# A change to a kernel

A Trainium2 kernel in Tile for eight cores. Each change is traced through the code before it is run; then its result is given, and at the end why.

## The reference

~~~python
import jax, jax.numpy as jnp
from jax import lax
import numpy as np
D_MODEL = 2048
BATCH = 1
SEQ = 1024
DEPTH = 1
GRID_W = 64
NA_HEADS = 8
NA_HEAD_DIM = 128
NA_WIDTH = NA_HEADS * NA_HEAD_DIM
NA_MAX_ROWS = 8
NA_COLS = 16
SG_GROUPS = 8
SG_GROUP_DIM = 128
SG_WIDTH = SG_GROUPS * SG_GROUP_DIM
SG_CHUNK = 128
SPLIT_WIDTHS = (NA_WIDTH, NA_WIDTH, NA_WIDTH, NA_WIDTH, SG_WIDTH, SG_WIDTH, SG_WIDTH, D_MODEL, D_MODEL)
N_IN = sum(SPLIT_WIDTHS)
SPLIT_POINTS = tuple(int(s) for s in np.cumsum(SPLIT_WIDTHS)[:-1])
RMS_EPS = 1e-6
LN_EPS = 1e-5
kernel_name = "hybrid_natten_gmlp_encoder"
def rms_norm(x, g):
    xf = x.astype(jnp.float32)
    y = xf * lax.rsqrt(jnp.mean(xf * xf, axis=-1, keepdims=True) + RMS_EPS)
    return (y * g.astype(jnp.float32)).astype(x.dtype)
def layer_norm(x, g, b):
    xf = x.astype(jnp.float32)
    mu = jnp.mean(xf, axis=-1, keepdims=True)
    xc = xf - mu
    var = jnp.mean(xc * xc, axis=-1, keepdims=True)
    y = xc * lax.rsqrt(var + LN_EPS) * g.astype(jnp.float32) + b.astype(jnp.float32)
    return y.astype(x.dtype)
def neighbourhood_attention(q, k, v, rpb, rows):
    kr = min(NA_MAX_ROWS, rows)
    col = jnp.arange(GRID_W)
    col_start = jnp.clip(col - NA_COLS // 2, 0, GRID_W - NA_COLS)
    col_idx = col_start[:, None] + jnp.arange(NA_COLS)[None, :]
    dc = col_idx - col[:, None] + (NA_COLS - 1)
    rpb_c = rpb[:, :, dc]
    scale = NA_HEAD_DIM ** -0.5
    b = q.shape[0]
    def one_row(r):
        rs = jnp.clip(r - kr // 2, 0, rows - kr)
        k_rows = lax.dynamic_slice_in_dim(k, rs, kr, axis=1)
        v_rows = lax.dynamic_slice_in_dim(v, rs, kr, axis=1)
        k_win = k_rows[:, :, col_idx]
        v_win = v_rows[:, :, col_idx]
        q_r = lax.dynamic_index_in_dim(q, r, axis=1, keepdims=False)
        dr = rs + jnp.arange(kr) - r + (NA_MAX_ROWS - 1)
        bias = rpb_c[:, dr].transpose(0, 2, 1, 3)
        s = jnp.einsum('bqhd,bkqchd->bhqkc', q_r, k_win).astype(jnp.float32) * scale
        s = s + bias[None].astype(jnp.float32)
        p = jax.nn.softmax(s.reshape(b, NA_HEADS, GRID_W, kr * NA_COLS), axis=-1)
        p = p.reshape(s.shape).astype(v.dtype)
        return jnp.einsum('bhqkc,bkqchd->bqhd', p, v_win)
    out = lax.map(one_row, jnp.arange(rows))
    return out.transpose(1, 0, 2, 3, 4)
def spatial_gating(u, v, ln_g, ln_b, w_s, b_s):
    b, t, _ = v.shape
    v = layer_norm(v, ln_g, ln_b)
    vc = v.reshape(b, t // SG_CHUNK, SG_CHUNK, SG_GROUPS, SG_GROUP_DIM)
    s = jnp.einsum('gst,bntgc->bnsgc', w_s, vc) + b_s.T[None, None, :, :, None]
    return u * s.reshape(b, t, SG_WIDTH)
def hybrid_layer(x, pre_g, post_g, w_in, rpb, ln_g, ln_b, w_s, b_s, w_pa, w_pb, w_out):
    b, t, _ = x.shape
    rows = t // GRID_W
    h = rms_norm(x, pre_g)
    proj = jnp.einsum('btd,dn->btn', h, w_in)
    q, k, v, z_a, u, vs, z_b, g_a, g_b = jnp.split(proj, SPLIT_POINTS, axis=-1)
    grid = (b, rows, GRID_W, NA_HEADS, NA_HEAD_DIM)
    y_a = neighbourhood_attention(q.reshape(grid), k.reshape(grid), v.reshape(grid), rpb, rows)
    y_a = y_a.reshape(b, t, NA_WIDTH) * jax.nn.silu(z_a)
    y_b = spatial_gating(u, vs, ln_g, ln_b, w_s, b_s) * jax.nn.silu(z_b)
    merged = (jax.nn.sigmoid(g_a) * jnp.einsum('btc,cd->btd', y_a, w_pa)
              + jax.nn.sigmoid(g_b) * jnp.einsum('btc,cd->btd', y_b, w_pb))
    out = jnp.einsum('btd,de->bte', merged, w_out)
    return x + rms_norm(out, post_g)
def setup_float32(seed: int = 0) -> dict:
    key = jax.random.key(0)
    ks = jax.random.split(key, 14)
    f32 = jnp.float32
    n = lambda k, shape: jax.random.normal(k, shape, f32)
    return {
        "x": n(ks[0], (BATCH, SEQ, D_MODEL)),
        "pre_norm_g": 1.0 + 0.02 * n(ks[1], (DEPTH, D_MODEL)),
        "post_norm_g": 1.0 + 0.02 * n(ks[2], (DEPTH, D_MODEL)),
        "w_in": n(ks[3], (DEPTH, D_MODEL, N_IN)) * D_MODEL ** -0.5,
        "na_rpb": 0.1 * n(ks[4], (DEPTH, NA_HEADS, 2 * NA_MAX_ROWS - 1, 2 * NA_COLS - 1)),
        "sg_ln_g": 1.0 + 0.02 * n(ks[5], (DEPTH, SG_WIDTH)),
        "sg_ln_b": 0.02 * n(ks[6], (DEPTH, SG_WIDTH)),
        "sg_w": n(ks[7], (DEPTH, SG_GROUPS, SG_CHUNK, SG_CHUNK)) * SG_CHUNK ** -0.5,
        "sg_b": 1.0 + 0.02 * n(ks[8], (DEPTH, SG_GROUPS, SG_CHUNK)),
        "w_proj_a": n(ks[9], (DEPTH, NA_WIDTH, D_MODEL)) * NA_WIDTH ** -0.5,
        "w_proj_b": n(ks[10], (DEPTH, SG_WIDTH, D_MODEL)) * SG_WIDTH ** -0.5,
        "w_out": n(ks[11], (DEPTH, D_MODEL, D_MODEL)) * D_MODEL ** -0.5,
    }
def reference_float32(x, pre_norm_g, post_norm_g, w_in, na_rpb, sg_ln_g, sg_ln_b, sg_w, sg_b,
              w_proj_a, w_proj_b, w_out):
    for l in range(DEPTH):
        x = hybrid_layer(x, pre_norm_g[l], post_norm_g[l], w_in[l], na_rpb[l], sg_ln_g[l],
                         sg_ln_b[l], sg_w[l], sg_b[l], w_proj_a[l], w_proj_b[l], w_out[l])
    return x
_first_inputs = setup_float32
def setup_float32(seed=0):
    import zlib
    import numpy as np
    out = dict(_first_inputs(seed))
    spreads = {}
    factors = {'post_norm_g': 31.014,
     'na_rpb': 107.651,
     'sg_ln_g': 95.514,
     'sg_ln_b': 92.795,
     'sg_b': 109.005,
     'w_proj_a': 3.451}
    for name, (base, spread) in spreads.items():
        noise = np.random.default_rng([zlib.crc32(name.encode()), seed]).standard_normal(out[name].shape)
        drawn = base * np.exp(spread * noise) if base else spread * noise
        out[name] = __import__('jax').numpy.asarray(drawn.astype(out[name].dtype))
    for name, factor in factors.items():
        out[name] = (out[name] * factor).astype(out[name].dtype)
    return out
_narrow_inputs = setup_float32
def setup_float32(seed=0):
    out = dict(_narrow_inputs(seed))
    wider = {'post_norm_g': 3.11, 'sg_ln_g': 4.63, 'sg_ln_b': 4.63, 'sg_b': 4.63}
    for name, times in wider.items():
        mean = out[name].mean()
        out[name] = (mean + times * (out[name] - mean)).astype(out[name].dtype)
    return out
_drawn_inputs = setup_float32
def setup_float32(seed=0):
    import zlib
    import numpy as np
    out = dict(_drawn_inputs(seed))
    spreads = {}
    factors = {}
    for name, (base, spread) in spreads.items():
        noise = np.random.default_rng([zlib.crc32(name.encode()), seed]).standard_normal(out[name].shape)
        drawn = base * np.exp(spread * noise) if base else spread * noise
        out[name] = __import__('jax').numpy.asarray(drawn.astype(out[name].dtype))
    for name, factor in factors.items():
        out[name] = (out[name] * factor).astype(out[name].dtype)
    return out
def setup_inputs():
    return {k: jnp.asarray(v).astype(jnp.bfloat16) for k, v in setup_float32(0).items()}
def reference(**inputs):
    out = reference_float32(**{k: v.astype(jnp.float32) for k, v in inputs.items()})
    return jax.tree.map(lambda v: v.astype(jnp.bfloat16), out)
~~~

## The kernel

This version passes the check below.

~~~python
from concourse import bass, mybir
F32 = mybir.dt.float32
BF = mybir.dt.bfloat16
ALU = mybir.AluOpType
ACT = mybir.ActivationFunctionType
AX = mybir.AxisListType
GROUPS = [list(range(8))]
NEG = -1.0e30
REST = {mybir.EngineType.PE, mybir.EngineType.DVE, mybir.EngineType.Activation, mybir.EngineType.Pool}
ALL8 = ("core_a", "core_b", "hbm")
def input_shard_spec():
    return {
        "post_norm_g": (None, ALL8),
        "na_rpb": (None, ALL8, None, None),
        "sg_ln_g": (None, ALL8),
        "sg_ln_b": (None, ALL8),
        "sg_w": (None, ALL8, None, None),
        "sg_b": (None, ALL8, None),
        "w_proj_a": (None, None, ALL8),
        "w_proj_b": (None, None, ALL8),
        "w_out": (None, None, ALL8),
    }
def kernel(tc, ins, outs):
    nc = tc.nc
    V, S, P, T, D = nc.vector, nc.scalar, nc.gpsimd, nc.tensor, nc.sync
    out = outs[0][0]
    x = ins["x"][0]
    w_in = ins["w_in"][0]
    pid = D.partition_id()
    from contextlib import ExitStack
    with ExitStack() as es:
        es.enter_context(tc.manual_schedule(engines={mybir.EngineType.SP}))
        cst = es.enter_context(tc.sbuf_pool(name="cst", bufs=1))
        wts = es.enter_context(tc.sbuf_pool(name="wts", bufs=1))
        act = es.enter_context(tc.sbuf_pool(name="act", bufs=1))
        shr = es.enter_context(tc.sbuf_pool(name="shr", bufs=1))
        hT = [shr.tile([128, 4096], BF, name=f"hT{p}", tag=f"hm{p}") for p in range(4)]
        rsr = shr.tile([128, 8, 129], F32, name="rsr")
        sta = shr.tile([128, 8, 8, 6], F32, name="sta")
        ya = [shr.tile([128, 8, 512], BF, name=f"ya{h}") for h in range(2)]
        yb = [shr.tile([128, 8, 512], BF, name=f"yb{h}") for h in range(2)]
        def hblk(k, t0, n):
            if k < 4:
                v = hT[0][:, 2048 * (k // 2):2048 * (k // 2) + 2048].rearrange("p (r f) -> p r f", r=8)
                return v[:, t0:t0 + n, 128 * (k % 2):128 * (k % 2) + 128]
            v = hT[k // 4][:].rearrange("p (r f) -> p r f", r=8)
            return v[:, t0:t0 + n, 128 * (k % 4):128 * (k % 4) + 128]
        shared1 = [t[:] for t in hT] + [rsr[:], sta[:]] + [t[:] for t in ya + yb]
        scr = nc.dram_tensor("rpb_rows", [66, 465], BF)
        with tc.collective(replica_groups=GROUPS, shared_outs=shared1, sems=11) as cc:
            sem = list(cc.sems)
            def gather(dst, src, i, pat):
                inc = cc.remote_dma_broadcast_einops(dst, src, remote_sem=sem[i], repeat=pat)
                cc.wait_inc(sem[i], inc, acquire=[dst])
            PIECES = [(0, 2), (2, 2), (4, 4), (8, 4), (12, 4)]
            with tc.psum_pool(name="ps0", bufs=1) as ps0, tc.manual_schedule(engines=REST):
                pida = S.partition_id()
                st = act.tile([16, 128], BF, name="st", tag="ptb", bufs=2)
                S.dma_start(out=st[:], in_=ins["pre_norm_g"][0].rearrange("(a b) -> a b", b=128))
                xo = act.tile([128, 2048], BF, name="xo", tag="xr", bufs=2)
                for a, b in ((0, 512), (512, 1024), (1024, 2048)):
                    D.dma_start(out=xo[:, a:b], in_=x[bass.ds(pid * 128, 128), a:b])
                w1 = [wts.tile([128, 4, 4, 128], BF, name=f"w1_{p}", tag=f"w1_{p}") for p in range(4)]
                def load_w1(k0, n, eng=D, pid=pid):
                    rows = w_in[128 * k0:128 * (k0 + n), :]
                    w = w1[k0 // 4][:, k0 % 4:k0 % 4 + n]
                    eng.dma_start(out=w[:, :, 3, :],
                                  in_=rows[:, bass.ds(pid * 128 + 5120, 128)].rearrange("(k p) n -> p k n", p=128))
                    if n == 2:
                        for k in range(2):
                            eng.dma_start(out=w[:, k, 0:3, :],
                                          in_=rows[128 * k:128 * k + 128, bass.ds(pid * 128, 3072)].rearrange(
                                              "p (s n) -> p s n", n=1024)[:, :, 0:128])
                    else:
                        for i in (2, 0, 1):
                            eng.dma_start(out=w[:, :, i, :],
                                          in_=rows[:, bass.ds(pid * 128 + 1024 * i, 128)].rearrange("(k p) n -> p k n", p=128))
                ident = cst.tile([128, 128], BF, name="ident")
                P.memset(ident[:], 0.0)
                P.affine_select(out=ident[:], in_=ident[:], pattern=[[-1, 128]], compare_op=ALU.not_equal,
                                fill=1.0, base=0, channel_multiplier=1)
                zero = act.tile([128, 512], BF, name="zero", tag="pr", bufs=2)
                V.memset(zero[:], 0.0)
                ones = cst.tile([128, 128], BF, name="ones")
                V.memset(ones[:], 1.0)
                eps = cst.tile([128, 1], F32, name="eps")
                V.memset(eps[:], 1e-6)
                j1 = cst.tile([128, 1], F32, name="j1")
                S.activation(j1[:], eps[:], ACT.Sqrt)
                load_w1(0, 2, S, pida)
                load_w1(2, 2, S, pida)
                mhalf = cst.tile([128, 8], F32, name="mhalf")
                V.memset(mhalf[:], -0.5)
                gT = cst.tile([128, 17], F32, name="gT")
                wT = cst.tile([128, 128], BF, name="wT")
                Tc = cst.tile([128, 128], F32, name="Tc")
                warm = ps0.tile([128, 512], F32, name="warm")
                def spin(n):
                    for _ in range(n):
                        T.matmul(warm[:], lhsT=zero[:, 0:128], rhs=zero[:], start=True, stop=True)
                spin(6)
                stp = ps0.tile([128, 16], BF, name="stp")
                T.transpose(stp[:], st[:], ident[0:16, 0:16])
                V.tensor_copy(gT[:, 0:16], stp[:])
                sq = act.tile([128, 2048], BF, name="sq", tag="ot", bufs=2)
                ss = act.tile([128, 4], F32, name="ss")
                for i in range(3):
                    S.activation(sq[:, 512 * i:512 * i + 512], xo[:, 512 * i:512 * i + 512], ACT.Square,
                                 accum_out=ss[:, i:i + 1])
                ms = act.tile([128, 2], F32, name="ms")
                rmsg = act.tile([128, 129], F32, name="rmsg", tag="os", bufs=4)
                dg = act.tile([128, 2, 128], BF, name="dg", tag="pn", bufs=2)
                def stats():
                    V.tensor_tensor_reduce(out=sq[:, 1536:2048], in0=xo[:, 1536:2048], in1=xo[:, 1536:2048], scale=1.0,
                                           scalar=0.0, op0=ALU.mult, op1=ALU.add, accum_out=ss[:, 3:4])
                    V.tensor_reduce(ms[:, 0:1], ss[:], AX.X, ALU.add)
                    S.activation(ms[:, 1:2], ms[:, 0:1], ACT.Sqrt, scale=1.0 / 2048, bias=eps[:])
                    V.reciprocal(rmsg[:, 128:129], ms[:, 1:2])
                    V.tensor_scalar(dg[:, 0, :], ident[:], rmsg[:, 128:129], None, ALU.mult)
                    V.scalar_tensor_tensor(dg[:, 1, :], ident[:], rmsg[:, 128:129], dg[:, 0, :], ALU.mult, ALU.subtract)
                for i, (k0, n) in enumerate(PIECES):
                    if i == 4:
                        stats()
                    tp = ps0.tile([128, 4, 128], BF, name="tp", bufs=3)
                    for b in range(n):
                        T.transpose(tp[:, b, :], xo[:, 128 * (k0 + b):128 * (k0 + b) + 128], ident[:])
                    h_ = act.tile([128, n, 128], BF, name=f"hs{i}", tag=f"hs{i}")
                    V.tensor_tensor(h_[:], tp[:, 0:n, :], gT[:, k0:k0 + n].unsqueeze(2).to_broadcast([128, n, 128]),
                                    ALU.mult)
                    dst = hT[0][:, 2048 * i:2048 * i + 2048] if i < 2 else hT[i - 1][:]
                    gather(dst.rearrange("p (r f) -> p r f", r=8), h_[:].rearrange("p a b -> p (a b)"), i,
                           "R p f -> S p R f")
                    if i in (1, 3, 4):
                        spin((0, 1, 0, 1, 3)[i])
                    if 1 <= i < 4:
                        nk, nn = PIECES[i + 1]
                        P.memset(w1[nk // 4][0:1, 0:1, :, 0:1], 0.0)
                        load_w1(nk, nn)
                rsp = ps0.tile([128, 128], F32, name="rsp")
                for i in range(2):
                    T.matmul(rsp[:], lhsT=ones[:], rhs=dg[:, i, :], start=(i == 0), stop=(i == 1))
                V.tensor_copy(rmsg[:, 0:128], rsp[:])
                gather(rsr[:], rmsg[:], 9, "R p f -> S p R f")
                wsg = cst.tile([128, 128], BF, name="wsg")
                P.dma_start(out=wsg[:], in_=ins["sg_w"][0, 0])
                bb = cst.tile([128, 128], BF, name="bb")
                P.dma_start(out=bb[:], in_=ins["sg_ln_b"][0].partition_broadcast(128))
                bsg = cst.tile([1, 128], BF, name="bsg")
                P.dma_start(out=bsg[:], in_=ins["sg_b"][0])
                P.dma_start(out=scr[:, :], in_=ins["na_rpb"][0, 0].flatten().partition_broadcast(66))
                pg = cst.tile([128, 256], BF, name="pg")
                P.dma_start(out=pg[:], in_=ins["post_norm_g"][0].partition_broadcast(128))
                lg = cst.tile([128, 1], BF, name="lg")
                P.dma_start(out=lg[:], in_=ins["sg_ln_g"][0].rearrange("(p o) -> p o", o=1))
                G = cst.tile([128, 14, 64], BF, name="G")
                for h in range(2):
                    P.dma_start(out=G[64 * h:64 * h + 64],
                                in_=bass.AP(scr[:, :].tensor, 465 + (1 - h) * 31 + 15, [[464, 64], [31, 14], [1, 64]]))
                Gi = cst.tile([128, 10, 64], BF, name="Gi")
                msk = cst.tile([128, 64], BF, name="msk")
                P.memset(msk[:], 0.0)
                for h in range(2):
                    r = slice(64 * h, 64 * h + 64)
                    P.affine_select(out=msk[r, 0:48], in_=msk[r, 0:48], pattern=[[1, 48]], compare_op=ALU.is_ge,
                                    fill=NEG, base=8, channel_multiplier=-1)
                    P.affine_select(out=msk[r, 16:64], in_=msk[r, 16:64], pattern=[[-1, 48]], compare_op=ALU.is_ge,
                                    fill=NEG, base=7 - 16, channel_multiplier=1)
                V.tensor_tensor(G[:], G[:], msk[:].unsqueeze(1).to_broadcast([128, 14, 64]), ALU.add)
                V.tensor_copy(Gi[:], G[:, 2:12, :])
                V.memset(Gi[0:64, 8:10, :], NEG)
                V.memset(Gi[64:128, 0:1, :], NEG)
                V.memset(Gi[64:128, 9:10, :], NEG)
                V.tensor_copy(gT[:, 16:17], lg[:])
            qT = act.tile([128, 1024], BF, name="qT")
            kT = act.tile([128, 1024], BF, name="kT")
            vv = act.tile([128, 8, 128], BF, name="vv")
            vsf = act.tile([128, 8, 128], F32, name="vsf", tag="vsf")
            stl = act.tile([128, 8, 6], F32, name="stl")
            with tc.psum_pool(name="ps1", bufs=1, reuse_waits="tile") as ps1:
                pv = [ps1.tile([128, 2, 256], F32, name=f"pv{i}") for i in range(4)]
                pq = [ps1.tile([128, 512], F32, name=f"pq{h}") for h in range(2)]
                pk = [ps1.tile([128, 512], F32, name=f"pk{h}") for h in range(2)]
                for k0, n in PIECES:
                    for t in range(8):
                        for k in range(k0, k0 + n):
                            T.matmul(pv[t // 2][:, t % 2, :], lhsT=hblk(k, t, 1)[:, 0, :],
                                     rhs=w1[k // 4][:, k % 4, 2:4, :],
                                     start=(k == 0 and t % 2 == 0), stop=(k == 15),
                                     skip_group_check=True)
                    for s, dst in ((0, pq), (1, pk)):
                        for h in range(2):
                            for k in range(k0, k0 + n):
                                T.matmul(dst[h][:].rearrange("p (a n) -> p a n", a=4), lhsT=w1[k // 4][:, k % 4, s, :],
                                         rhs=hblk(k, 4 * h, 4), start=(k == 0), stop=(k == 15))
                for i in range(4):
                    for j in range(2):
                        t = 2 * i + j
                        S.mul(vv[:, t, :], pv[i][:, j, 0:128], rsr[:, t, 128:129])
                        V.bn_stats(stl[:, t, :], pv[i][:, j, 128:256])
                    S.copy(vsf[:, 2 * i:2 * i + 2, :], pv[i][:, :, 128:256])
                gather(sta[:].rearrange("p a b c -> p a (b c)"), stl[:].rearrange("p b c -> p (b c)"), 4 + 6, "R p f -> S p R f")
                for h in range(2):
                    c = slice(512 * h, 512 * h + 512)
                    V.scalar_tensor_tensor(qT[:, c].rearrange("p (a n) -> p a n", a=4),
                                           pq[h][:].rearrange("p (a n) -> p a n", a=4), 128 ** -0.5,
                                           rsr[:, 4 * h:4 * h + 4, 0:128], ALU.mult, ALU.mult)
                    V.tensor_tensor(kT[:, c].rearrange("p (a n) -> p a n", a=4),
                                    pk[h][:].rearrange("p (a n) -> p a n", a=4),
                                    rsr[:, 4 * h:4 * h + 4, 0:128], ALU.mult)
            wz = []
            for p in range(4):
                w = wts.tile([128, 4, 3, 128], BF, name=f"wz_{p}", tag=f"wz_{p}")
                rows = w_in[512 * p:512 * p + 512, :]
                for i, s in enumerate((3, 6, 4)):
                    D.dma_start(
                        out=w[:, :, i, :],
                        in_=rows[:, bass.ds(pid * 128 + 1024 * s, 128)].rearrange("(k p) n -> p k n", p=128),
                    )
                wz.append(w)
            wpa = wts.tile([128, 8, 256], BF, name="wpa")
            D.dma_start(out=wpa[:], in_=ins["w_proj_a"][0].rearrange("(k p) n -> p k n", p=128))
            wpb = wts.tile([128, 8, 256], BF, name="wpb")
            D.dma_start(out=wpb[:], in_=ins["w_proj_b"][0].rearrange("(k p) n -> p k n", p=128))
            ps2 = es.enter_context(tc.psum_pool(name="ps2", bufs=1, reuse_waits="tile"))
            def acc_tile():
                return ps2.tile([128, 512], F32, name="acc", tag="acc", bufs=4)
            def proj_in(w, i, width, h):
                ps = acc_tile()
                for k in range(16):
                    p, b = k // 4, k % 4
                    lhsT = w[p][:, b, i, :] if width == 1 else w[p][:, b, 128 * i:128 * i + 128]
                    T.matmul(ps[:].rearrange("p (a n) -> p a n", a=4), lhsT=lhsT, rhs=hblk(k, 4 * h, 4),
                             start=(k == 0), stop=(k == 15))
                return ps
            z2a = act.tile([128, 1024], F32, name="z2a", tag="z2a")
            z2b = act.tile([128, 1024], F32, name="z2b")
            uz = act.tile([128, 1024], F32, name="uz")
            def rsv(h):
                return rsr[:, 4 * h:4 * h + 4, 0:128]
            def r4(ap):
                return ap.rearrange("p (a n) -> p a n", a=4)
            def silu2(dst, ps, h):
                c = slice(512 * h, 512 * h + 512)
                V.tensor_tensor(r4(dst[:, c]), r4(ps[:]), rsv(h), ALU.mult)
                th = act.tile([128, 512], F32, name="th", tag="th", bufs=2)
                S.activation(th[:], dst[:, c], ACT.Tanh, scale=0.5)
                V.scalar_tensor_tensor(dst[:, c], th[:], 1.0, dst[:, c], ALU.add, ALU.mult)
            def attention(j):
                if j < 2:
                    k0, nb, tab = 0, 4, G[:, (6 if j == 0 else 4):(14 if j == 0 else 12), :]
                elif j < 6:
                    k0, nb, tab = j - 2, 5, Gi[:]
                else:
                    k0, nb, tab = 4, 4, G[:, (2 if j == 6 else 0):(10 if j == 6 else 8), :]
                n = 128 * nb
                sp = ps2.tile([128, 640], F32, name="sp")
                T.matmul(sp[:, 0:512], lhsT=qT[:, 128 * j:128 * j + 128], rhs=kT[:, 128 * k0:128 * k0 + 512],
                         start=True, stop=True)
                if nb == 5:
                    T.matmul(sp[:, 512:640], lhsT=qT[:, 128 * j:128 * j + 128],
                             rhs=kT[:, 128 * k0 + 512:128 * k0 + 640], start=True, stop=True)
                sb = act.tile([128, 640], F32, name="sb", tag="sb", bufs=2)
                mx = act.tile([128, 4], F32, name="mx", tag="mx", bufs=2)
                V.tensor_tensor_reduce(out=sb[:, 0:n], in0=sp[:, 0:n], in1=tab.rearrange("p a b -> p (a b)"),
                                       scale=1.0, scalar=-3.0e38, op0=ALU.add, op1=ALU.max,
                                       accum_out=mx[:, 0:1])
                V.tensor_scalar(mx[:, 1:2], mx[:, 0:1], -1.0, None, ALU.mult)
                pr = act.tile([128, 640], BF, name="pr", tag="pr", bufs=2)
                S.activation(pr[:, 0:n], sb[:, 0:n], ACT.Exp, bias=mx[:, 1:2], accum_out=mx[:, 2:3])
                V.reciprocal(mx[:, 3:4], mx[:, 2:3])
                pn = act.tile([128, 640], BF, name="pn", tag="pn", bufs=2)
                V.tensor_scalar(pn[:, 0:n], pr[:, 0:n], mx[:, 3:4], None, ALU.mult)
                pt = ps2.tile([128, 640], BF, name="pt")
                for b in range(nb):
                    T.transpose(pt[:, 128 * b:128 * b + 128], pn[:, 128 * b:128 * b + 128], ident[:])
                ptb = act.tile([128, 640], BF, name="ptb", tag="ptb", bufs=2)
                S.copy(ptb[:, 0:n], pt[:, 0:n])
                return k0, nb, ptb
            zas = [proj_in(wz, 0, 1, h) for h in range(2)]
            for h in range(2):
                silu2(z2a, zas[h], h)
            for h in range(2):
                op = ps2.tile([128, 512], F32, name="op")
                for jj in range(4):
                    k0, nb, ptb = attention(4 * h + jj)
                    for b in range(nb):
                        T.matmul(op[:, 128 * jj:128 * jj + 128], lhsT=vv[:, k0 + b, :],
                                 rhs=ptb[:, 128 * b:128 * b + 128], start=(b == 0), stop=(b == nb - 1))
                yo = act.tile([128, 512], BF, name=f"yao{h}", tag=f"hs{1 + h}")
                V.scalar_tensor_tensor(yo[:], op[:], 0.5, z2a[:, 512 * h:512 * h + 512], ALU.mult, ALU.mult)
                gather(ya[h][:], yo[:], 5 + h, "R p f -> S p R f")
            wtp = ps2.tile([128, 128], BF, name="wtp", tag="pt")
            T.transpose(wtp[:], wsg[:], ident[:])
            V.tensor_copy(wT[:], wtp[:])
            tps = ps2.tile([128, 128], F32, name="tps", tag="op")
            T.matmul(tps[:], lhsT=bb[:], rhs=wT[:], start=True, stop=False)
            T.matmul(tps[:], lhsT=ones[0:1, :], rhs=bsg[:], start=False, stop=True)
            V.tensor_copy(Tc[:], tps[:])
            mv = act.tile([128, 8, 2], F32, name="mv")
            for t in range(8):
                tmp = act.tile([128, 8, 6], F32, name="tmp", tag="tmp", bufs=2)
                V.tensor_copy(tmp[:], sta[:, :, t, :])
                V.bn_aggr(mv[:, t, :], tmp[:].rearrange("p a b -> p (a b)"))
            ve = act.tile([128, 8], F32, name="ve")
            rcol = rsr[:, :, 128]
            V.tensor_tensor(ve[:], mv[:, :, 1], rcol, ALU.mult)
            V.tensor_tensor(ve[:], ve[:], rcol, ALU.mult)
            V.tensor_scalar(ve[:], ve[:], 1e-5, None, ALU.add)
            rl = act.tile([128, 8], F32, name="rl")
            P.tensor_tensor(rl[:], ve[:], mhalf[:], ALU.pow)
            V.tensor_tensor(rl[:], rl[:], rcol, ALU.mult)
            vn = act.tile([128, 8, 128], BF, name="vn")
            for t in range(8):
                V.tensor_scalar(vn[:, t, :], vsf[:, t, :], mv[:, t, 0:1], rl[:, t:t + 1], ALU.subtract, ALU.mult)
            zbs = [proj_in(wz, 1, 1, h) for h in range(2)]
            for h in range(2):
                silu2(z2b, zbs[h], h)
                P.tensor_tensor(r4(z2b[:, 512 * h:512 * h + 512]), r4(z2b[:, 512 * h:512 * h + 512]), rsv(h), ALU.mult)
            us = [proj_in(wz, 2, 1, h) for h in range(2)]
            for h in range(2):
                c = slice(512 * h, 512 * h + 512)
                V.scalar_tensor_tensor(uz[:, c], us[h][:], 0.5, z2b[:, c], ALU.mult, ALU.mult)
            for h in range(2):
                c = slice(512 * h, 512 * h + 512)
                gps = ps2.tile([128, 4, 128], F32, name="op", tag="op")
                for t in range(4):
                    T.matmul(gps[:, t, :], lhsT=vn[:, 4 * h + t, :], rhs=wT[:], start=True, stop=True)
                sgv = act.tile([128, 4, 128], F32, name="sgv", tag="th", bufs=2)
                V.scalar_tensor_tensor(sgv[:], gps[:], gT[:, 16:17],
                                       Tc[:].unsqueeze(1).to_broadcast([128, 4, 128]), ALU.mult, ALU.add)
                yo = act.tile([128, 512], BF, name=f"ybo{h}", tag=f"hs{3 + h}")
                V.tensor_tensor(yo[:], sgv[:].rearrange("p a b -> p (a b)"), uz[:, c], ALU.mult)
                gather(yb[h][:], yo[:], 7 + h, "R p f -> S p R f")
            wg = []
            for p in range(4):
                w = wts.tile([128, 4, 512], BF, name=f"wg_{p}", tag=f"w1_{p}")
                rows = w_in[512 * p:512 * p + 512, :]
                for i in range(2):
                    D.dma_start(
                        out=w[:, :, 256 * i:256 * i + 256],
                        in_=rows[:, bass.ds(pid * 256 + 7168 + 2048 * i, 256)].rearrange("(k p) n -> p k n", p=128),
                    )
                wg.append(w)
            sig = {}
            for h in range(2):
                sg4 = act.tile([128, 4, 512], BF, name=f"sig{h}", tag="z2a" if h == 0 else "vsf")
                for i in range(4):
                    ps = proj_in(wg, i, 2, h)
                    th = act.tile([128, 512], F32, name="th", tag="th", bufs=2)
                    V.tensor_tensor(r4(th[:]), r4(ps[:]), rsv(h), ALU.mult)
                    S.activation(th[:], th[:], ACT.Tanh, scale=0.5)
                    V.tensor_scalar(sg4[:, i, :], th[:], 1.0, 0.5, ALU.add, ALU.mult)
                    sig[i, h] = sg4[:, i, :]
            wo = []
            for p in range(4):
                w = wts.tile([128, 4, 256], BF, name=f"wo_{p}", tag=f"wz_{p}")
                D.dma_start(out=w[:], in_=ins["w_out"][0][512 * p:512 * p + 512, :].rearrange("(k p) n -> p k n", p=128))
                wo.append(w)
        mg = [[shr.tile([128, 8, 512], BF, name=f"mg{h}{b}", tag=f"hm{2 * h + b}") for b in range(2)] for h in range(2)]
        og = [shr.tile([128, 8, 129], F32, name=f"og{n}") for n in range(8)]
        shared2 = [mg[h][b][:] for h in range(2) for b in range(2)] + [t[:] for t in og]
        with tc.collective(replica_groups=GROUPS, shared_outs=shared2, sems=12) as cc:
            sem = list(cc.sems)
            def gather2(dst, src, i, pat):
                inc = cc.remote_dma_broadcast_einops(dst, src, remote_sem=sem[i], repeat=pat)
                cc.wait_inc(sem[i], inc, acquire=[dst])
            xt = []
            for n in range(8):
                if n < 2:
                    t = act.tile([128, 2048], BF, name=f"x{n}", tag="xr", bufs=2)
                elif n < 4:
                    t = act.tile([128, 2048], BF, name=f"x{n}", tag="z2b" if n == 2 else "uz")
                else:
                    t = wts.tile([128, 2048], BF, name=f"x{n}", tag=f"w1_{n - 4}")
                D.dma_start(out=t[:], in_=x[128 * n:128 * n + 128, :])
                xt.append(t)
            def evict(n, po):
                os_ = act.tile([128, 129], F32, name=f"os{n}", tag="os", bufs=4)
                junk = act.tile([128, 256], BF, name="junk", tag="pr", bufs=2)
                S.activation(junk[:], po[:], ACT.Square, accum_out=os_[:, 128:129])
                V.tensor_tensor(os_[:, 0:128].bitcast(BF), po[:], pg[:], ALU.mult)
                gather2(og[n][:], os_[:], 4 + n, "R p f -> S p R f")
            sms = {}
            def stat(n):
                sm = act.tile([128, 3], F32, name="sm", tag="sm", bufs=4)
                V.tensor_reduce(sm[:, 0:1], og[n][:, :, 128], AX.X, ALU.add)
                S.activation(sm[:, 1:2], sm[:, 0:1], ACT.Sqrt, scale=1.0 / 2048, bias=eps[:])
                sms[n] = sm
            def scale(n, pieces):
                sm = sms[n]
                V.reciprocal(sm[:, 2:3], sm[:, 1:2])
                ot = (act.tile([128, 8, 256], BF, name="ot", tag="ot", bufs=2) if n % 4 < 2 else
                      act.tile([128, 8, 256], BF, name="ot", tag="z2a" if n % 4 == 2 else "vsf"))
                o = og[n][:, :, 0:128].bitcast(BF)
                for a, b, e in pieces:
                    if e == "S":
                        S.mul(ot[:, a:b, :], o[:, a:b, :], sm[:, 2:3])
                    else:
                        V.tensor_scalar(ot[:, a:b, :], o[:, a:b, :], sm[:, 2:3], None, ALU.mult)
                return ot
            def add(n, ot, pieces):
                xv = xt[n][:].rearrange("p (r e) -> p r e", r=8)
                for a, b in pieces:
                    V.tensor_tensor(ot[:, a:b, :], ot[:, a:b, :], xv[:, a:b, :], ALU.add)
                    D.dma_start(out=out[128 * n:128 * n + 128, 256 * a:256 * b],
                                in_=ot[:, a:b, :].rearrange("p r e -> p (r e)"))
            ots = {}
            def step(n):
                if 0 <= n - 3 < 8:
                    stat(n - 3)
                    ots[n - 3] = scale(n - 3, [(0, 6, "S"), (6, 8, "V")] if n < 9 else
                                       [(0, 4, "S"), (4, 8, "V")] if n == 9 else [(0, 3, "S"), (3, 8, "V")])
                if 0 <= n - 4 < 7:
                    add(n - 4, ots[n - 4], [(4, 8), (0, 4)])
            with tc.manual_schedule(engines=REST):
                for h in range(2):
                    for b in range(2):
                        pa = acc_tile()
                        for r in range(8):
                            T.matmul(pa[:], lhsT=wpa[:, r, 128 * b:128 * b + 128], rhs=ya[h][:, r, :],
                                     start=(r == 0), stop=(r == 7))
                        m1 = act.tile([128, 512], F32, name="m1", tag="th", bufs=2)
                        V.tensor_tensor(m1[:], pa[:], sig[b, h], ALU.mult)
                        pb = acc_tile()
                        for r in range(8):
                            T.matmul(pb[:], lhsT=wpb[:, r, 128 * b:128 * b + 128], rhs=yb[h][:, r, :],
                                     start=(r == 0), stop=(r == 7))
                        m2 = act.tile([128, 512], F32, name="m2", tag="sb", bufs=2)
                        V.tensor_tensor(m2[:], pb[:], sig[2 + b, h], ALU.mult)
                        mo = act.tile([128, 512], BF, name=f"mo{h}{b}", tag=f"hs{1 + 2 * h + b}")
                        V.tensor_tensor(mo[:], m1[:], m2[:], ALU.add)
                        gather2(mg[h][b][:], mo[:], 2 * h + b, "R p f -> S p R f")
                junk0 = act.tile([128, 1], F32, name="junk0")
                S.activation(junk0[:], sig[3, 1][:, 0:1], ACT.Sqrt)
                for n in range(8):
                    h, i = n // 4, n % 4
                    po = ps2.tile([128, 256], F32, name="acc", tag="acc", bufs=4)
                    for b in range(2):
                        for r in range(8):
                            kb = 2 * r + b
                            T.matmul(po[:], lhsT=mg[h][b][:, r, 128 * i:128 * i + 128], rhs=wo[kb // 4][:, kb % 4, :],
                                     start=(b == 0 and r == 0), stop=(b == 1 and r == 7))
                    evict(n, po)
                    step(n)
                for n in range(8, 11):
                    step(n)
                add(7, ots[7], [(0, 3), (3, 8)])
~~~

## The check

Each version is built for the chip and then run in the instruction-level simulator with its race detector on. The run must end, and the outputs must be finite and agree with the reference within bounds. A version can fail by a data race, a semaphore race, a deadlock, NaN or inf, wrong values, a read of memory that it has not written, or a refusal by the build. The simulator fills memory that was never written with NaN and refuses most reads of bytes that still belong to an earlier tile. Tile gives a tile its slot at its first write; tiles of one tag take their slots in the order in which the code first writes them, while other ready work may be reordered; a deadlock over slots is found when the kernel is built. The race detector takes semaphore waits and drains, with what follows from them, as order. Queue order serves between TensorE's matmuls and transposes, except in the row-tile case below; on another engine it does not order a compute instruction's write after an earlier compute instruction's read, whatever the distance. It also counts as data races, when nothing orders them, two engines on one PSUM bank and 32-partition quadrant, reads included; two matmuls from different row tiles of one tiling mode into one bank and quadrant; and two Pool instructions in which different Q7 cores both read or both write the same 16 partitions, the cores being counted from each operand's start partition. A wait on an engine's compute instruction covers its earlier compute instructions. Most reads of SBUF or PSUM bytes last written under another tensor's name are refused, padding included.

## Change 1, to the kernel above

~~~diff
--- before.py
+++ after.py
@@ -39,20 +39,21 @@
         sta = shr.tile([128, 8, 8, 6], F32, name="sta")
         ya = [shr.tile([128, 8, 512], BF, name=f"ya{h}") for h in range(2)]
         yb = [shr.tile([128, 8, 512], BF, name=f"yb{h}") for h in range(2)]
+        PIECES = [(0, 1), (1, 1), (2, 2), (4, 4), (8, 4), (12, 4)]
+        def hpiece(i):
+            k0, n = PIECES[i]
+            return hT[k0 // 4][:, 1024 * (k0 % 4):1024 * (k0 % 4 + n)].rearrange("p (r f) -> p r f", r=8)
         def hblk(k, t0, n):
-            if k < 4:
-                v = hT[0][:, 2048 * (k // 2):2048 * (k // 2) + 2048].rearrange("p (r f) -> p r f", r=8)
-                return v[:, t0:t0 + n, 128 * (k % 2):128 * (k % 2) + 128]
-            v = hT[k // 4][:].rearrange("p (r f) -> p r f", r=8)
-            return v[:, t0:t0 + n, 128 * (k % 4):128 * (k % 4) + 128]
+            i = max(j for j in range(6) if PIECES[j][0] <= k)
+            c = 128 * (k - PIECES[i][0])
+            return hpiece(i)[:, t0:t0 + n, c:c + 128]
         shared1 = [t[:] for t in hT] + [rsr[:], sta[:]] + [t[:] for t in ya + yb]
         scr = nc.dram_tensor("rpb_rows", [66, 465], BF)
-        with tc.collective(replica_groups=GROUPS, shared_outs=shared1, sems=11) as cc:
+        with tc.collective(replica_groups=GROUPS, shared_outs=shared1, sems=12) as cc:
             sem = list(cc.sems)
             def gather(dst, src, i, pat):
                 inc = cc.remote_dma_broadcast_einops(dst, src, remote_sem=sem[i], repeat=pat)
                 cc.wait_inc(sem[i], inc, acquire=[dst])
-            PIECES = [(0, 2), (2, 2), (4, 4), (8, 4), (12, 4)]
             with tc.psum_pool(name="ps0", bufs=1) as ps0, tc.manual_schedule(engines=REST):
                 pida = S.partition_id()
                 st = act.tile([16, 128], BF, name="st", tag="ptb", bufs=2)
@@ -66,8 +67,8 @@
                     w = w1[k0 // 4][:, k0 % 4:k0 % 4 + n]
                     eng.dma_start(out=w[:, :, 3, :],
                                   in_=rows[:, bass.ds(pid * 128 + 5120, 128)].rearrange("(k p) n -> p k n", p=128))
-                    if n == 2:
-                        for k in range(2):
+                    if n <= 2:
+                        for k in range(n):
                             eng.dma_start(out=w[:, k, 0:3, :],
                                           in_=rows[128 * k:128 * k + 128, bass.ds(pid * 128, 3072)].rearrange(
                                               "p (s n) -> p s n", n=1024)[:, :, 0:128])
@@ -87,7 +88,8 @@
                 V.memset(eps[:], 1e-6)
                 j1 = cst.tile([128, 1], F32, name="j1")
                 S.activation(j1[:], eps[:], ACT.Sqrt)
-                load_w1(0, 2, S, pida)
+                load_w1(0, 1, S, pida)
+                load_w1(1, 1, S, pida)
                 load_w1(2, 2, S, pida)
                 mhalf = cst.tile([128, 8], F32, name="mhalf")
                 V.memset(mhalf[:], -0.5)
@@ -119,28 +121,22 @@
                     V.tensor_scalar(dg[:, 0, :], ident[:], rmsg[:, 128:129], None, ALU.mult)
                     V.scalar_tensor_tensor(dg[:, 1, :], ident[:], rmsg[:, 128:129], dg[:, 0, :], ALU.mult, ALU.subtract)
                 for i, (k0, n) in enumerate(PIECES):
-                    if i == 4:
+                    if i == 5:
                         stats()
                     tp = ps0.tile([128, 4, 128], BF, name="tp", bufs=3)
                     for b in range(n):
                         T.transpose(tp[:, b, :], xo[:, 128 * (k0 + b):128 * (k0 + b) + 128], ident[:])
-                    h_ = act.tile([128, n, 128], BF, name=f"hs{i}", tag=f"hs{i}")
+                    h_ = act.tile([128, n, 128], BF, name=f"hs{i}", tag=f"hs{i - 1}" if i else "hsa")
                     V.tensor_tensor(h_[:], tp[:, 0:n, :], gT[:, k0:k0 + n].unsqueeze(2).to_broadcast([128, n, 128]),
                                     ALU.mult)
-                    dst = hT[0][:, 2048 * i:2048 * i + 2048] if i < 2 else hT[i - 1][:]
-                    gather(dst.rearrange("p (r f) -> p r f", r=8), h_[:].rearrange("p a b -> p (a b)"), i,
+                    gather(hpiece(i), h_[:].rearrange("p a b -> p (a b)"), i,
                            "R p f -> S p R f")
-                    if i in (1, 3, 4):
-                        spin((0, 1, 0, 1, 3)[i])
-                    if 1 <= i < 4:
+                    if i >= 2:
+                        spin((1, 1, 1, 2)[i - 2])
+                    if 2 <= i < 5:
                         nk, nn = PIECES[i + 1]
                         P.memset(w1[nk // 4][0:1, 0:1, :, 0:1], 0.0)
                         load_w1(nk, nn)
-                rsp = ps0.tile([128, 128], F32, name="rsp")
-                for i in range(2):
-                    T.matmul(rsp[:], lhsT=ones[:], rhs=dg[:, i, :], start=(i == 0), stop=(i == 1))
-                V.tensor_copy(rmsg[:, 0:128], rsp[:])
-                gather(rsr[:], rmsg[:], 9, "R p f -> S p R f")
                 wsg = cst.tile([128, 128], BF, name="wsg")
                 P.dma_start(out=wsg[:], in_=ins["sg_w"][0, 0])
                 bb = cst.tile([128, 128], BF, name="bb")
@@ -154,7 +150,7 @@
                 P.dma_start(out=lg[:], in_=ins["sg_ln_g"][0].rearrange("(p o) -> p o", o=1))
                 G = cst.tile([128, 14, 64], BF, name="G")
                 for h in range(2):
-                    P.dma_start(out=G[64 * h:64 * h + 64],
+                    D.dma_start(out=G[64 * h:64 * h + 64],
                                 in_=bass.AP(scr[:, :].tensor, 465 + (1 - h) * 31 + 15, [[464, 64], [31, 14], [1, 64]]))
                 Gi = cst.tile([128, 10, 64], BF, name="Gi")
                 msk = cst.tile([128, 64], BF, name="msk")
@@ -180,25 +176,31 @@
                 pv = [ps1.tile([128, 2, 256], F32, name=f"pv{i}") for i in range(4)]
                 pq = [ps1.tile([128, 512], F32, name=f"pq{h}") for h in range(2)]
                 pk = [ps1.tile([128, 512], F32, name=f"pk{h}") for h in range(2)]
-                for k0, n in PIECES:
-                    for t in range(8):
-                        for k in range(k0, k0 + n):
-                            T.matmul(pv[t // 2][:, t % 2, :], lhsT=hblk(k, t, 1)[:, 0, :],
-                                     rhs=w1[k // 4][:, k % 4, 2:4, :],
-                                     start=(k == 0 and t % 2 == 0), stop=(k == 15),
-                                     skip_group_check=True)
-                    for s, dst in ((0, pq), (1, pk)):
-                        for h in range(2):
+                with tc.manual_schedule(engines={mybir.EngineType.PE}):
+                    for k0, n in PIECES:
+                        for t in range(8):
                             for k in range(k0, k0 + n):
-                                T.matmul(dst[h][:].rearrange("p (a n) -> p a n", a=4), lhsT=w1[k // 4][:, k % 4, s, :],
-                                         rhs=hblk(k, 4 * h, 4), start=(k == 0), stop=(k == 15))
+                                T.matmul(pv[t // 2][:, t % 2, :], lhsT=hblk(k, t, 1)[:, 0, :],
+                                         rhs=w1[k // 4][:, k % 4, 2:4, :],
+                                         start=(k == 0 and t % 2 == 0), stop=(k == 15),
+                                         skip_group_check=True)
+                        if k0 == 0:
+                            for i in range(2):
+                                T.matmul(pk[1][:, 0:128], lhsT=ones[:], rhs=dg[:, i, :], start=(i == 0), stop=(i == 1))
+                            V.tensor_copy(rmsg[:, 0:128], pk[1][:, 0:128])
+                            gather(rsr[:], rmsg[:], 10, "R p f -> S p R f")
+                        for s, dst in ((0, pq), (1, pk)):
+                            for h in range(2):
+                                for k in range(k0, k0 + n):
+                                    T.matmul(dst[h][:].rearrange("p (a n) -> p a n", a=4), lhsT=w1[k // 4][:, k % 4, s, :],
+                                             rhs=hblk(k, 4 * h, 4), start=(k == 0), stop=(k == 15))
                 for i in range(4):
                     for j in range(2):
                         t = 2 * i + j
                         S.mul(vv[:, t, :], pv[i][:, j, 0:128], rsr[:, t, 128:129])
                         V.bn_stats(stl[:, t, :], pv[i][:, j, 128:256])
                     S.copy(vsf[:, 2 * i:2 * i + 2, :], pv[i][:, :, 128:256])
-                gather(sta[:].rearrange("p a b c -> p a (b c)"), stl[:].rearrange("p b c -> p (b c)"), 4 + 6, "R p f -> S p R f")
+                gather(sta[:].rearrange("p a b c -> p a (b c)"), stl[:].rearrange("p b c -> p (b c)"), 11, "R p f -> S p R f")
                 for h in range(2):
                     c = slice(512 * h, 512 * h + 512)
                     V.scalar_tensor_tensor(qT[:, c].rearrange("p (a n) -> p a n", a=4),
@@ -288,7 +290,7 @@
                                  rhs=ptb[:, 128 * b:128 * b + 128], start=(b == 0), stop=(b == nb - 1))
                 yo = act.tile([128, 512], BF, name=f"yao{h}", tag=f"hs{1 + h}")
                 V.scalar_tensor_tensor(yo[:], op[:], 0.5, z2a[:, 512 * h:512 * h + 512], ALU.mult, ALU.mult)
-                gather(ya[h][:], yo[:], 5 + h, "R p f -> S p R f")
+                gather(ya[h][:], yo[:], 6 + h, "R p f -> S p R f")
             wtp = ps2.tile([128, 128], BF, name="wtp", tag="pt")
             T.transpose(wtp[:], wsg[:], ident[:])
             V.tensor_copy(wT[:], wtp[:])
@@ -330,7 +332,7 @@
                                        Tc[:].unsqueeze(1).to_broadcast([128, 4, 128]), ALU.mult, ALU.add)
                 yo = act.tile([128, 512], BF, name=f"ybo{h}", tag=f"hs{3 + h}")
                 V.tensor_tensor(yo[:], sgv[:].rearrange("p a b -> p (a b)"), uz[:, c], ALU.mult)
-                gather(yb[h][:], yo[:], 7 + h, "R p f -> S p R f")
+                gather(yb[h][:], yo[:], 8 + h, "R p f -> S p R f")
             wg = []
             for p in range(4):
                 w = wts.tile([128, 4, 512], BF, name=f"wg_{p}", tag=f"w1_{p}")
@@ -357,7 +359,7 @@
                 D.dma_start(out=w[:], in_=ins["w_out"][0][512 * p:512 * p + 512, :].rearrange("(k p) n -> p k n", p=128))
                 wo.append(w)
         mg = [[shr.tile([128, 8, 512], BF, name=f"mg{h}{b}", tag=f"hm{2 * h + b}") for b in range(2)] for h in range(2)]
-        og = [shr.tile([128, 8, 129], F32, name=f"og{n}") for n in range(8)]
+        og = [shr.tile([128, 8, 258], BF, name=f"og{n}") for n in range(8)]
         shared2 = [mg[h][b][:] for h in range(2) for b in range(2)] + [t[:] for t in og]
         with tc.collective(replica_groups=GROUPS, shared_outs=shared2, sems=12) as cc:
             sem = list(cc.sems)
@@ -375,15 +377,15 @@
                 D.dma_start(out=t[:], in_=x[128 * n:128 * n + 128, :])
                 xt.append(t)
             def evict(n, po):
-                os_ = act.tile([128, 129], F32, name=f"os{n}", tag="os", bufs=4)
+                os_ = act.tile([128, 258], BF, name=f"os{n}", tag="os", bufs=4)
                 junk = act.tile([128, 256], BF, name="junk", tag="pr", bufs=2)
-                S.activation(junk[:], po[:], ACT.Square, accum_out=os_[:, 128:129])
-                V.tensor_tensor(os_[:, 0:128].bitcast(BF), po[:], pg[:], ALU.mult)
+                S.activation(junk[:], po[:], ACT.Square, accum_out=os_[:, 256:258].bitcast(F32))
+                V.tensor_tensor(os_[:, 0:256], po[:], pg[:], ALU.mult)
                 gather2(og[n][:], os_[:], 4 + n, "R p f -> S p R f")
             sms = {}
             def stat(n):
                 sm = act.tile([128, 3], F32, name="sm", tag="sm", bufs=4)
-                V.tensor_reduce(sm[:, 0:1], og[n][:, :, 128], AX.X, ALU.add)
+                V.tensor_reduce(sm[:, 0:1], og[n][:, :, 256:258].bitcast(F32)[:, :, 0], AX.X, ALU.add)
                 S.activation(sm[:, 1:2], sm[:, 0:1], ACT.Sqrt, scale=1.0 / 2048, bias=eps[:])
                 sms[n] = sm
             def scale(n, pieces):
@@ -391,7 +393,7 @@
                 V.reciprocal(sm[:, 2:3], sm[:, 1:2])
                 ot = (act.tile([128, 8, 256], BF, name="ot", tag="ot", bufs=2) if n % 4 < 2 else
                       act.tile([128, 8, 256], BF, name="ot", tag="z2a" if n % 4 == 2 else "vsf"))
-                o = og[n][:, :, 0:128].bitcast(BF)
+                o = og[n][:, :, 0:256]
                 for a, b, e in pieces:
                     if e == "S":
                         S.mul(ot[:, a:b, :], o[:, a:b, :], sm[:, 2:3])
@@ -408,7 +410,7 @@
             def step(n):
                 if 0 <= n - 3 < 8:
                     stat(n - 3)
-                    ots[n - 3] = scale(n - 3, [(0, 6, "S"), (6, 8, "V")] if n < 9 else
+                    ots[n - 3] = scale(n - 3, [(0, 5, "S"), (5, 8, "V")] if n < 9 else
                                        [(0, 4, "S"), (4, 8, "V")] if n == 9 else [(0, 3, "S"), (3, 8, "V")])
                 if 0 <= n - 4 < 7:
                     add(n - 4, ots[n - 4], [(4, 8), (0, 4)])
~~~

### Trace

1. The diff, hunk by hunk.
- `PIECES` gets six entries. `hpiece` and `hblk` re-index `hT`. First collective: `sems=12`.
- `load_w1`: `n <= 2` branch, and three calls on S instead of two.
- Transpose loop: tags `hsa`, `hs0`..`hs4`; `stats()` at i == 5; new spin counts. The `rsp` tile, its copy and its gather are removed.
- The `G` load moves from P to D.
- `ps1`: the PE stream is put in manual order, and the statistics matmuls go to `pk[1][:, 0:128]` with gather index 10. `sta` moves to 11, `ya` to 6 and 7, `yb` to 8 and 9.
- `og` and `os_` become `[.., 258]` BF, with an F32 view of elements 256:258.
- `scale` splits 5/3 instead of 6/2.

2. `hpiece`, by hand.
- i=0 gives `hT[0][:, 0:1024]`, eight ranks of 128. i=1 gives 1024:2048, also width 128. i=2 gives 2048:4096, width 256. i=3, 4 and 5 give the whole of `hT[1]`, `hT[2]` and `hT[3]`, width 512.
- Sources `[128, n*128]` have widths 128, 128, 256, 512, 512, 512, so each matches.
- `hblk`: k=0 gives i=0, c=0. k=1 gives i=1, c=0. k=3 gives i=2, c=128. k=9 gives i=4, c=128. k=15 gives i=5, c=384.
- Every 128-column block is read where its gather put it, and later `proj_in` calls use the same function.

3. Semaphores. Pieces take 0..5, `6 + h` gives 6 and 7, `8 + h` gives 8 and 9, then `rsr` 10 and `sta` 11. That is twelve distinct indices with `sems=12`, one gather each. Could an old index survive? The diff renumbers 9, `4 + 6`, `5 + h` and `7 + h`, and no other `gather` call but the pieces' exists in the first collective. The second collective keeps 2h+b (0..3) and 4+n (4..11) out of 12.

4. `load_w1`.
- (0,1): `w1[0][:, 0:1]`; section 3 is `[128,1,128]` from a `(k p)` view with k=1, and sections 0..2 come from one DMA.
- (1,1): `k0 % 4` = 1, so `w1[0][:, 1:2]`. (2,2) fills slots 2 and 3.
- In the loop, i=2, 3, 4 load `PIECES[3]`, `[4]`, `[5]`, i.e. `w1[1]`, `w1[2]`, `w1[3]`, each after its four-element memset.
- All sixteen k-blocks are written before the matmuls read them.

5. Tags and spins. `hsa` holds 256 bytes and `hs0` drops from 512 to 256, so the sum is unchanged. `hs1` holds 2 blocks and later `yao0` and `mo00`; `hs2`..`hs4` hold 1024-byte tiles as their later users do. First writes follow code order, and each later tile waits for the release of the earlier one, whose last reader is a send. The spin tuple is indexed 0..3 for i=2..5. `tp` still has three slots for six trips, each read only by the V multiply.

6. The moved statistics matmuls. `dg` and `rmsg[:, 128:129]` are written by `stats()` at i=5, in V order before `ps1`. PE in order: eight `pv` matmuls for k=0, then two `ones` x `dg` matmuls into `pk[1][:, 0:128]` with start, then stop. V then copies that to `rmsg[:, 0:128]`, and `rmsg` (all 129 columns now written) is sent. PE continues with `pq[0]`, `pq[1]`, `pk[0]`, `pk[1]` at k=0.

7. Does the first group corrupt `pk[1]`? The Trainium skill's PSUM page says a matmul with `first_mm` clears the bits over the bank and quadrants and overwrites. The k=0 matmul into `pk[1]` has start=True over all 512 columns, so the statistics values and their bits vanish. k=1..15 add onto it. `pk[1]` is 512 fp32, exactly one bank, so no other group's bits are touched. The statistics group is closed by stop before the new one opens, leaving no two open groups in the bank.

8. Could V read `pk[1]` while PE writes that bank? The k=0 `pk[1]` matmul overlaps the copy's columns 0:128, so it is a write after a read on one tile, and Tile supplies the wait. Between them PE writes only `pq[0]`, `pq[1]` and `pk[0]`, which are separate banks. The first writes over the banks of `ps0`, such as those of the `pv` tiles, are governed by pool release.

9. Can the new PE-V-PE chain close a cycle?
- PE at `pk[1]` k=0 waits for the V copy. V may stand behind the `G` add, `Gi` and `gT[:, 16:17]` work, which waits for the DMAs of `G` and `lg`.
- The `G` DMA on D waits for the `scr` write issued by P. P's earlier work waits on nothing later than `h_` for the pieces.
- None of these waits on a `ps1` matmul.
- Across cores: the first `pv` matmul waits for piece 0 from all peers. Every core sends all pieces without reading `hT`, so `rsr` is sent everywhere. `sta` needs `pv` complete, after it. No cycle appears, whichever engine issues the sends.

10. `rsr` now arrives later; is any read earlier? `S.mul(vv...)`, the `qT`/`kT` evictions and `rsv` all follow the gather and its `acquire=[dst]` in code. Raw `bn_stats` needs none.

11. `G` on D. `scr` is written by a P DMA and read through an `AP` on the same `scr` tensor. The DMA page says that two DMAs on one queue are not ordered, so the earlier P-to-P form needed a completion wait too; that dependency follows the tensor rather than the queue. The highest index for h=0 is 465+46+63*464+13*31+63 = 30209, below 66*465 = 30690. A plain copy with equal dtype is legal on D, and 64*14 runs over 16 engines are far under 65,535 descriptors. In SP order the load follows all `load_w1` calls and precedes `wz`, so it only delays.

12. `og`/`os_` layout. 258 BF = 516 bytes = 129 F32, so slot sizes match `rmsg` in tag `os`, and `og` is still 8*516 = 4128 bytes. Elements 256:258 start at 516r + 512, a multiple of 4, so the F32 operand is aligned. Does the view shrink properly? The last dimension of 2 becomes 1 and the step 258 becomes 129, both whole. `[:, :, 0]` is `[128, 8]`, and `accum_out` is `[128, 1]` F32, so accumulation stays fp32.

13. Coverage of `os_`: V writes 0:256 and S writes 256:258, disjoint bytes, both before the send. All 258 elements are written, under one tile's name. The readers of `og` are 0:256 and the F32 pair, all filled by that gather. The remaining dependence is on the builder accepting a shrinking bitcast on a strided view; nothing printed contradicts it.

14. `scale` pieces (0,5) and (5,8) cover eight ranks. `add` at 4:8 touches rank 4 from S and 5..7 from V; both writes precede it in code on the same `ot`, so the cross-engine wait is tracked.

15. Weighing. No step found a fault. The riskiest new access is the loan of `pk[1]` for the statistics; it closes by `start=(k == 0)` over the full bank and by Tile's wait on the V copy of the same tile. What is left is the bitcast form and the nested manual PE order, neither shown to break. The forecast is a pass.

Verdict before the run: it passes the check (chance of passing: 84 in 100).

### Result

The version produced NaN or inf.

~~~text
concourse.bass_interp.WorkerFailure: Worker process crashed during simulation: 1 (exit code 1), 2 (exit code 1), 3 (exit code 1), 4 (exit code 1), 5 (exit code 1), 6 (exit code 1), 7 (exit code 1), 8 (exit code 1)
Worker 1 raised bass_rust.NonfiniteError: os3_1365 has 2 nan elements, 0.006056201550387597%
(The other workers' errors are in this exception's `raised`, and on stderr.)
~~~

## Trying a fix

Worker 1's message counts 2 NaN elements in `os3_1365`; 0.006056% of 33024 is 2, and 33024 is 128 * 258, so the tile is counted as BF. `evict` lets `accum_out=os_[:, 256:258].bitcast(F32)` store an fp32 sum there. Its low 16 bits are arbitrary mantissa bits, and read as BF they are NaN when eight of them form an all-ones exponent and the mantissa is nonzero. The sum itself can be finite. `os_ = act.tile([128, 258], BF, ...)` set this off; `og` receives the same bytes. A repair must give both tiles a dtype in which every element is finite. F32 does: each packed pair takes its exponent from a finite BF product. The send copies `os_` into `og`, so the pair and its views change together.

~~~diff
--- before.py
+++ after.py
@@ -360,5 +360,5 @@
                 wo.append(w)
         mg = [[shr.tile([128, 8, 512], BF, name=f"mg{h}{b}", tag=f"hm{2 * h + b}") for b in range(2)] for h in range(2)]
-        og = [shr.tile([128, 8, 258], BF, name=f"og{n}") for n in range(8)]
+        og = [shr.tile([128, 8, 129], F32, name=f"og{n}") for n in range(8)]
         shared2 = [mg[h][b][:] for h in range(2) for b in range(2)] + [t[:] for t in og]
         with tc.collective(replica_groups=GROUPS, shared_outs=shared2, sems=12) as cc:
@@ -378,13 +378,13 @@
                 xt.append(t)
             def evict(n, po):
-                os_ = act.tile([128, 258], BF, name=f"os{n}", tag="os", bufs=4)
+                os_ = act.tile([128, 129], F32, name=f"os{n}", tag="os", bufs=4)
                 junk = act.tile([128, 256], BF, name="junk", tag="pr", bufs=2)
-                S.activation(junk[:], po[:], ACT.Square, accum_out=os_[:, 256:258].bitcast(F32))
-                V.tensor_tensor(os_[:, 0:256], po[:], pg[:], ALU.mult)
+                S.activation(junk[:], po[:], ACT.Square, accum_out=os_[:, 128:129])
+                V.tensor_tensor(os_[:, 0:128].bitcast(BF), po[:], pg[:], ALU.mult)
                 gather2(og[n][:], os_[:], 4 + n, "R p f -> S p R f")
             sms = {}
             def stat(n):
                 sm = act.tile([128, 3], F32, name="sm", tag="sm", bufs=4)
-                V.tensor_reduce(sm[:, 0:1], og[n][:, :, 256:258].bitcast(F32)[:, :, 0], AX.X, ALU.add)
+                V.tensor_reduce(sm[:, 0:1], og[n][:, :, 128], AX.X, ALU.add)
                 S.activation(sm[:, 1:2], sm[:, 0:1], ACT.Sqrt, scale=1.0 / 2048, bias=eps[:])
                 sms[n] = sm
@@ -394,5 +394,5 @@
                 ot = (act.tile([128, 8, 256], BF, name="ot", tag="ot", bufs=2) if n % 4 < 2 else
                       act.tile([128, 8, 256], BF, name="ot", tag="z2a" if n % 4 == 2 else "vsf"))
-                o = og[n][:, :, 0:256]
+                o = og[n][:, :, 0:128].bitcast(BF)
                 for a, b, e in pieces:
                     if e == "S":
~~~

The sum is again one F32 element, and each packed pair of finite BF products is a finite F32 value, so neither tile should report NaN. Sizes stay at 516 bytes per `os_` row and 4128 bytes per `og`, with the form that passed before. The six pieces, the statistics in `pk[1]`, the `G` load and the 5/3 split remain. The remaining risk is a race or a wrong value after `os3` that the stop hid; the trace suggests neither. Chance of passing: 91 in 100.

The patched version passed the check.

The run confirms that with `os_` and `og` declared F32 the check finds no NaN; it was not run on a chip. The bytes stored and sent are the same, so the patch only quieted the check. It gives up the plain BF layout and keeps the other hunks, none tested alone. "A repair must give both tiles a dtype" overstates: a separate F32 tile for the sum could serve, and no printed message names `og`.

## Why change 1 failed

Rule: the check tests most operands that an instruction or a DMA reads, this send's source among them, in the dtype of the view they are read through, and the send reads `os_[:]` without a bitcast, so in the tile's BF. The instruction that met the value is not named. With uniform low bits, 127 of 32768 patterns read as a bf16 NaN, about 0.5 per 128-partition tile. Before the change the F32 label protected these lines: the sum was one float.

On a chip the same bytes would be copied and read back as F32 and bf16, so only the checker objects (not run).

The trace in hindsight. Step 13 went wrong in leaving only the builder's acceptance of the bitcast open. What step 12 says of alignment, sizes and the step of 129 holds, but it did not ask what the stored bits read as in bf16; step 13 rested on "All 258 elements are written, under one tile's name". It was assumed that finite values written through a view stay finite under the tile's own dtype. The check fails a version for NaN or inf, so the store through `.bitcast(F32)` called for a reading of its two halves as well. The odds, about 0.5 per tile over 64 tiles on eight cores, would have made a hit nearly certain. Step 12 also passed `og` for size, alignment and step alone; it carries the same halves after the gather, but `stat` reads them only through `.bitcast(F32)`, where they are one float.

Step 15 ranked the `pk[1]` loan as riskiest and saw in the bitcast only a question of builder acceptance. The patched version keeps that loan, so its run supports steps 6 to 9. The arithmetic in steps 2, 3 and 11 recounts correctly.

To carry over. When a change redeclares a mixed-type tile, read each stored bit pattern under the dtype of every view that reads it, which is the declared one where there is no bitcast: an F32 read as bf16 can show a NaN in its low half, while finite bf16 pairs read as F32 stay finite.
